# Transformer block: windowed attention and gated delta rule, merged, then FFN

A Trainium2 kernel in raw Bass, and a series of changes to it. Each change is traced through the code, then its result is given.

The kernel runs one block over 1024 tokens of width 1024: a norm, projections, a gated delta-rule path and a windowed attention path, their merge, a feed-forward stage, a per-layer-embedding stage and a final norm. Weight blocks are streamed by DMA into the two buffers `raw[0]` and `raw[1]`; the scalar engine copies each block into `w_hi` or `dw_hi` and gpsimd subtracts to make `w_lo` or `dw_lo`, so that three matmul products per step recover the precision of the split operands. Five engine streams are written by hand, with every SBUF buffer at a fixed address and every dependency between engines carried by a counting semaphore. `raw_loaded`, `hi_made` and `lo_made` order the weight ring, `acc_ready` and `acc_read` order the two projection accumulators, and `x_loaded`, `norm_hi` and `norm_lo` order the first normalised input.

## The inputs

The reference program's inputs, by name, type and shape:

~~~text
x: float32 [1, 1024, 1024]
p: float32 [1, 1, 1024, 256]
g_mix: float32 [1, 1024]
w_in: float32 [1, 1024, 5640]
conv_w: float32 [1, 4, 1536]
a_log: float32 [1, 4]
dt_bias: float32 [1, 4]
rel_bias: float32 [1, 8, 257]
w_onorm: float32 [1, 128]
w_branch_a: float32 [1, 512, 1024]
w_branch_b: float32 [1, 512, 1024]
w_out: float32 [1, 1024, 1024]
g_ffn: float32 [1, 1024]
w_gate_up: float32 [1, 1024, 5632]
w_down: float32 [1, 2816, 1024]
g_ple: float32 [1, 1024]
w_ple_gate: float32 [1, 1024, 1024]
w_ple_proj: float32 [1, 256, 1024]
g_final: float32 [1024]
~~~

## The kernel

This version passes the check below. Parts that the changes do not touch are left out, as marked.

~~~python
import numpy as np
import concourse.bass as bass
from concourse import mybir
from contextlib import ExitStack
S, D, P = 1024, 1024, 128
KT = D // P
HALF = 512
TOK_TILES = S // P
CHUNK = 64
A_HEADS, A_DIM, LOOKBACK, REL_CLIP = 8, 64, 8, 128
PAIRS = A_HEADS // 2
WINDOW = 5 * P
B_HEADS, B_DIM = 4, 128
CONV = 4
D_FF = 2816
GROUPS = D_FF // (2 * P)
EPS = 1e-6
NEG = -1e30
C_IDENT, C_ONES, C_CUM, C_CHUNK, C_MASK, C_LEVEL = 0, 128, 256, 384, 512, 640
LEVELS = (1, 2, 4, 8, 16, 32)
C_EPS = C_LEVEL + 128 * len(LEVELS)
C_QKS = C_EPS + 1
N_CONST = C_QKS + 12
P_GMIX, P_GFFN, P_GPLE, P_GFIN, P_CONV = 0, 8, 16, 24, 32
P_ONORM = P_CONV + 12 * CONV
P_ALOG, P_DTB = P_ONORM + 1, P_ONORM + 5
N_PARAM = P_ONORM + 9
BLK_A, BLK_G, BLK_M = 13, 29, 45
BLK_O = BLK_M + 8
BLK_F = BLK_O + 8
BLK_P = BLK_F + 6 * GROUPS
N_BLK = BLK_P + 2 + 16
JOB_A, JOB_G, JOB_M = BLK_A, BLK_G, BLK_M
JOB_O = JOB_M + 2 * 8
JOB_F = JOB_O + 8
JOB_T = JOB_F + 4 + 12 * (GROUPS - 1)
JOB_P = JOB_T + 8
FILL_B = (1, 4, 2) + (2, 2) * 4 + (1, 2) + (1, 1, 1, 2, 1)
FILL_A = (4, 3, 3, 3, 3, 3, 3, 3, 2, 2, 2, 2, 2, 2, 2, 2, 2, 2, 3)
def ffn_jobs(i):
    if isinstance(i, int) and i == 0:
        return [JOB_F + c for c in range(4)], []
    base = JOB_F + 4 + (i - 1) * 12
    return [base + 3 * c for c in range(4)], [base + 3 * (n // 2) + 1 + n % 2 for n in range(8)]
def ple_block(m):
    return BLK_P + m + (2 if m else 0)
def cuts(counts):
    ends = [sum(counts[:n + 1]) for n in range(len(counts))]
    return list(zip([0] + ends, ends))
def hybrid_block(nc, x_t, p_t, blocks, consts_d, params_d, bias_d, out_t, spill):
    f32, f32r = mybir.dt.float32, mybir.dt.float32r
    ALU, ACT, AX = mybir.AluOpType, mybir.ActivationFunctionType, mybir.AxisListType
    ds = bass.ds
    ctx = ExitStack()
    with ctx:
        BASE = 16512
        K = 1024
        def at(name, shape, dt, offset):
            return nc.alloc_sbuf_tensor_at(name, shape, dt, offset=BASE + offset)
        def sem(name):
            return ctx.enter_context(nc.semaphore(name))
# ... lines 62 to 73 left out
        yb_lo = at("yb_lo", [P, 4, S], f32r, 112 * K)
        h2_hi = at("h2_hi", [P, 8, S], f32r, 64 * K)
        h2_lo = at("h2_lo", [P, 8, S], f32r, 96 * K)
        mixb = at("mixb", [P, 12, S], f32, 96 * K)
        x_sb = at("x_sb", [P, 8, S], f32, 128 * K)
        raw = [at(f"raw{s}", [P, 1024], f32, 160 * K + 4 * K * s) for s in range(2)]
        w_hi = [at(f"w_hi{s}", [P, 8, P], f32r, 168 * K + 8 * K * s) for s in range(2)]
        w_lo = [at(f"w_lo{s}", [P, 8, P], f32r, 172 * K + 8 * K * s) for s in range(2)]
        consts = at("consts", [P, N_CONST], f32, 184 * K)
        params = at("params", [P, N_PARAM], f32, 190 * K)
        rstd = at("rstd", [P, S], f32, 191 * K)
        tmp = [at(f"tmp{n}", [P, HALF], f32, 195 * K + 2 * K * n) for n in range(6)]
        off = [207 * K]
        def tiny(name, n, dt=f32):
            off[0] += 32
            return at(name, [P, n], dt, off[0] - 32)
        nmax = tiny("nmax", 4)
        psum_row = tiny("psum_row", 4)
        rsum = tiny("rsum", 4)
        rate_a = tiny("rate_a", 4)
        assert off[0] <= 212848
        sq = [at(f"sq{n}", [P, S], f32, 64 * K + 4 * K * n) for n in range(2)]
        sumsq = at("sumsq", [P, S], f32, 72 * K)
        sumsq2 = at("sumsq2", [P, S], f32, 203 * K)
        convin = at("convin", [P, S + 4], f32, 76 * K)
        conv = [at(f"conv{n}", [P, S], f32, 81 * K + 4 * K * n) for n in range(2)]
        lnb = at("lnb", [P, S], f32, 89 * K)
        inv_l2 = at("inv_l2", [P, S], f32, 64 * K)
        sqv = [at(f"sqv{n}", [P, S], f32, 68 * K + 4 * K * n) for n in range(2)]
        spots = [144 * K + 2 * K * n for n in range(8)] + [64 * K + 2 * K * n for n in range(16)]
        spot = iter(spots)
        def four(name):
            return at(name, [P, 4, P], f32, next(spot))
# ... lines 107 to 144 left out
        def heads(a):
            return a.unsqueeze(1).to_broadcast([P, 4, P])
        acc = [ctx.enter_context(nc.psum_tensor(f"acc{n}", [P, HALF], f32)) for n in range(2)]
        pair_a = ctx.enter_context(nc.psum_tensor("pair_a", [P, 1024], f32))
        pair_b = ctx.enter_context(nc.psum_tensor("pair_b", [P, 1024], f32))
        one = [ctx.enter_context(nc.psum_tensor(f"one{n}", [P, HALF], f32)) for n in range(2)]
        def bank(n):
            t = (pair_a, pair_a, pair_b, pair_b, one[0], one[1])[n]
            c = (0, HALF, 0, HALF, 0, 0)[n]
            return t[:, c:c + HALF]
        def bank4(n):
            return bank(n).rearrange("p (h i) -> p h i", h=4)
        def sems(names):
            return [sem(n) for n in names.split()]
        params_loaded, smalls_loaded, hi_made, lo_made, acc_ready = sems(
            "params_loaded smalls_loaded hi_made lo_made acc_ready")
        x_loaded = [sem(f"x_loaded{k}") for k in range(8)]
        raw_loaded = [sem(f"raw_loaded{s}") for s in range(2)]
        acc_read = [sem(f"acc_read{s}") for s in range(2)]
        norm_hi, norm_lo, sq_made, sq_added, stat_ready, rstd_ready = sems(
            "norm_hi norm_lo sq_made sq_added stat_ready rstd_ready")
        sq0_made, sq0_added = sems("sq0_made sq0_added")
        conv_done, silu_done, l2_sq, l2_sum, l2_ln, l2_inv, l2_done = sems(
            "conv_done silu_done l2_sq l2_sum l2_ln l2_inv l2_done")
        bd_rows_made, bd_ready, bd_scaled, bd_ln, rate_made, g_made, gc_ready, gc_read, gc_made = sems(
            "bd_rows_made bd_ready bd_scaled bd_ln rate_made g_made gc_ready gc_read gc_made")
        (tiles_in, gb_made, gcb_ready, kk_ready, tok_ready, gamb_made, dtmp_made, dec_made, aT_made, qg_made, vtok_made,
         keys_made, tt0_made, t0_ready, t0_made, aoff_made, n_ready, n_made, tn_ready, t_updated, tt_ready, tt_updated,
         wk_ready, nwk_made, wv_ready, w_made, o_ready, ds_ready, state_made, o_made) = sems(
            "tiles_in gb_made gcb_ready kk_ready tok_ready gamb_made dtmp_made dec_made aT_made qg_made vtok_made "
            "keys_made tt0_made t0_ready t0_made aoff_made n_ready n_made tn_ready t_updated tt_ready tt_updated "
            "wk_ready nwk_made wv_ready w_made o_ready ds_ready state_made o_made")
        bias_loaded = [sem(f"bias_loaded{q}") for q in range(2)]
        spilled = [sem(f"spilled{s}") for s in range(2)]
        gates_loaded = [sem(f"gates_loaded{s}") for s in range(2)]
        (qkv_loaded, z_loaded, vt_ready, vt_made, sc_ready, sc_read, max_made, pr_made, prT_ready, prT_made, oa_ready,
         ya_norm, yT_ready, yT_hi, yT_lo) = sems(
            "qkv_loaded z_loaded vt_ready vt_made sc_ready sc_read max_made pr_made prT_ready prT_made oa_ready ya_norm "
            "yT_ready yT_hi yT_lo")
        o_sq, o_sum, o_ln, o_inv, o_normed, z_silu, yb_made, yb_h, yb_l = sems(
            "o_sq o_sum o_ln o_inv o_normed z_silu yb_made yb_h yb_l")
        gate_sig, merged_made, mg_h, mg_l = sems("gate_sig merged_made mg_h mg_l")
        f_silu, f_scaled, f_hi, f_lo = sems("f_silu f_scaled f_hi f_lo")
        p_loaded, p_hi, p_lo, pg_sig, x4_made, out_made, out_stored = sems(
            "p_loaded p_hi p_lo pg_sig x4_made out_made out_stored")
        class Num:
            def __init__(self, reg, step, base):
                self.reg, self.step, self.base = reg, step, base
            def __add__(self, n):
                return Num(self.reg, self.step, self.base + n)
            @property
            def parity(self):
                return self.base % 2
            @property
            def value(self):
                return self.base if self.reg is None else self.reg * self.step + self.base
            @property
            def turn(self):
                return self.base // 2 if self.reg is None else self.reg * (self.step // 2) + self.base // 2
        def num(n):
            return Num(None, 0, n)
        def tile_job(t, c):
            return num(JOB_A + 1 + c + 2 * t) if isinstance(t, int) else Num(t, 2, JOB_A + 1 + c)
        def lin(reg, step, base):
            return base if reg is None else reg * step + base
        def flat(t):
            return t[:, :, :].rearrange("p a b -> p (a b)")
        def half_of(h):
            return slice(h * HALF, (h + 1) * HALF)
        def settle(eng):
            eng.wait_ge(smalls_loaded, 16)
        def split_hi(act, n, dst, free):
            act.wait_ge(raw_loaded[n.parity], (n.turn + 1) * 16)
            if free is not None:
                act.wait_ge(acc_ready, free)
            nc.scalar.activation(dst, raw[n.parity][:, :], ACT.Copy).then_inc(hi_made, 1)
        def split_lo(pool, n, dst, hi):
            pool.wait_ge(hi_made, (n + 1).value)
            nc.gpsimd.tensor_tensor(dst, raw[n.parity][:, :], hi.bitcast(f32), ALU.subtract).then_inc(lo_made, 1)
        def fetch_hi(act, n, free):
            split_hi(act, n, flat(w_hi[n.parity]), free)
        def fetch_lo(pool, n):
            split_lo(pool, n, flat(w_lo[n.parity]), flat(w_hi[n.parity]))
        def fetch_down_hi(act, n, g, free):
            for r in range(2):
                split_hi(act, n + r, dw_hi[g][:, r, :], free)
        def fetch_down_lo(pool, n, g):
            for r in range(2):
                split_lo(pool, n + r, dw_lo[g][:, r, :], dw_hi[g][:, r, :])
        def project(pe, job, w, src, ks, block_no=None, source_wait=None, between=None):
            for half in range(2):
                project_half(pe, job, w, src, ks, half, half, block_no if half == 0 else None,
                             source_wait if half == 0 else None)
                if half == 0 and between is not None:
                    between()
        def project_half(pe, job, w, src, ks, bank_no, half, block_no=None, source_wait=None):
            if block_no is not None:
                pe.wait_ge(lo_made, (block_no + 1).value)
            if not (isinstance(job, int) and job == 0):
                pe.wait_ge(acc_read[bank_no], job)
            for n, (kw, kx) in enumerate(ks):
                if source_wait is not None:
                    source_wait(n)
                for a, b in ((0, 0), (0, 1), (1, 0)):
                    last = nc.tensor.matmul(acc[bank_no][:, :], w[a](kw), src[b][:, kx, half_of(half)],
                                            start=(n == 0 and a == b), stop=(n == len(ks) - 1 and a == 1))
            last.then_inc(acc_ready, 1)
        def fill(pe, jobs, cut):
            for s in range(*cut):
                n, half, k = jobs[s // 16], s % 16 // 8, s % 8
                if s % 16 == 0:
                    pe.wait_ge(lo_made, (n + 1).value)
                if k == 0:
                    pe.wait_ge(acc_read[half], n.value)
# ... lines 259 to 261 left out
                if k == 7:
                    last.then_inc(acc_ready, 1)
        def spills(jobs):
            return jobs * 16 + 16
        def stage_out(dve, n, half):
            dve.wait_ge(spilled[n.parity], spills((n + -JOB_A).turn))
            job_done(dve, n.value, half)
            nc.vector.tensor_tensor(stage[n.parity][:, half_of(half)], acc[half][:, :], rstd[:, half_of(half)],
                                    ALU.mult).then_inc(acc_read[half], 1)
        def ring(n):
            return (lambda k: w_hi[n.parity][:, k, :]), (lambda k: w_lo[n.parity][:, k, :])
        def down_w(g, j):
            return (lambda r: dw_hi[g][:, r, j * P:(j + 1) * P]), (lambda r: dw_lo[g][:, r, j * P:(j + 1) * P])
        ALL = [(k, k) for k in range(8)]
        hx, h2x, mgx = (h_hi, h_lo), (h2_hi, h2_lo), (mg_hi, mg_lo)
        def job_done(eng, job, half):
            eng.wait_ge(acc_ready, job * 2 + (half + 1))
        def evacuated(eng, job, half):
            eng.wait_ge(acc_read[half], job + 1)
        def stat_sum(pe, ss):
            for half in range(2):
                last = nc.tensor.matmul(pair_a[:, half_of(half)], ones, ss[:, half_of(half)], start=True, stop=True)
            last.then_inc(stat_ready, 1)
        def stat_rstd(act, n, scratch):
            act.wait_ge(stat_ready, n)
            nc.scalar.activation(scratch[:, :], pair_a[:, :], ACT.Ln, bias=eps_col, scale=1.0 / D)
            act.drain()
            nc.scalar.activation(rstd[:, :], scratch[:, :], ACT.Exp, scale=-0.5).then_inc(rstd_ready, 1)
        def residual_hi(act, job, j, half, gcol, count):
            act.wait_ge(acc_read[half], job + 1)
            nc.scalar.activation(h2_hi[:, j, half_of(half)], x_sb[:, j, half_of(half)], ACT.Copy,
                                 scale=params[:, gcol + j:gcol + j + 1]).then_inc(norm_hi, 1)
            squares(act, j, half, count)
        def squares(act, j, half, count):
            c = count + 2 * j + half
            if c >= 4:
                act.wait_ge(sq_added, c - 3)
            nc.scalar.activation(tmp[c % 4][:, :], x_sb[:, j, half_of(half)], ACT.Square).then_inc(sq_made, 1)
        def residual_lo(dve, j, half, gcol, count):
            dve.wait_ge(norm_hi, count + 2 * j + half + 1)
            nc.vector.scalar_tensor_tensor(h2_lo[:, j, half_of(half)], x_sb[:, j, half_of(half)],
                                           params[:, gcol + j:gcol + j + 1],
                                           h2_hi[:, j, half_of(half)].bitcast(f32), ALU.mult, ALU.subtract
                                           ).then_inc(norm_lo, 1)
        def add_squares(pool, j, half, count):
            c = count + 2 * j + half
            pool.wait_ge(sq_made, c + 1)
            if j == 0:
                nc.gpsimd.tensor_copy(sumsq2[:, half_of(half)], tmp[c % 4][:, :]).then_inc(sq_added, 1)
            else:
                pool.wait_ge(sq_added, c - 1)
                nc.gpsimd.tensor_tensor(sumsq2[:, half_of(half)], sumsq2[:, half_of(half)], tmp[c % 4][:, :],
                                        ALU.add).then_inc(sq_added, 1)
        fill_b, fill_a = cuts(FILL_B), cuts(FILL_A)
        FETCH_STEP = [max(0, [e > 16 * c for s, e in fill_a].index(True)) for c in range(3)]
        HALF_STEP = [[e >= 8 * (h + 1) for s, e in fill_a].index(True) for h in range(6)]
        HALF_PLACE = [[e >= 8 * (h + 1) for s, e in fill_b].index(True) for h in range(4)]
        block = ctx.enter_context(nc.Block())
        @block.sync
        def _(sp):
            sp.dma_start(params[:, :], params_d).then_inc(params_loaded, 16)
            for k in range(8):
                sp.dma_start(x_sb[:, k, :], x_t[k]).then_inc(x_loaded[k], 16)
                if k == 0:
                    sp.dma_start(raw[0][:, :], blocks[0]).then_inc(raw_loaded[0], 16)
            sp.dma_start(raw[1][:, :], blocks[1]).then_inc(raw_loaded[1], 16)
            sp.dma_start(consts[:, :], consts_d).then_inc(smalls_loaded, 16)
            def load(i, s):
                sp.wait_ge(lo_made, i * 2 + (s - 1))
                src = blocks[ds(i * 2 + s, 1)].rearrange("a p n -> (a p) n")
                sp.dma_start(raw[s][:, :], src).then_inc(raw_loaded[s], 16)
            def store(n):
                for half in range(2):
                    sp.wait_ge(acc_read[half], (n + 1).value)
                dst = spill[ds((n + -JOB_A).value, 1)].rearrange("a p n -> (a p) n")
                sp.dma_start(dst, stage[n.parity][:, :]).then_inc(spilled[n.parity], 16)
            with sp.Fori(1, (JOB_A + 3) // 2) as i:
                load(i, 0)
                load(i, 1)
            with sp.Fori((JOB_A + 3) // 2, (JOB_M + 3) // 2) as i:
                for s in range(2):
                    load(i, s)
                    store(Num(i, 2, s - 3))
            with sp.Fori((JOB_M + 3) // 2, N_BLK // 2) as i:
                load(i, 0)
                load(i, 1)
            if N_BLK % 2:
                sp.wait_ge(lo_made, N_BLK - 2)
                sp.dma_start(raw[(N_BLK - 1) % 2][:, :], blocks[N_BLK - 1]).then_inc(raw_loaded[(N_BLK - 1) % 2], 16)
            for m in range(16):
                cols = half_of(m // 8)
                sp.wait_ge(out_made, m + 1)
                sp.dma_start(out_t[m % 8, :, cols], out_sb[:, m % 8, cols]).then_inc(out_stored, 16)
            sp.wait_ge(out_stored, 16 * 16)
        @block.gpsimd
        def _(pool):
            g = nc.gpsimd
            fetch_lo(pool, num(0))
            fetch_lo(pool, num(1))
            with pool.Fori(1, 7) as i:
                fetch_lo(pool, Num(i, 2, 0))
                fetch_lo(pool, Num(i, 2, 1))
            fetch_lo(pool, num(BLK_A + 1))
            with pool.Fori(0, TOK_TILES) as t:
                n = Num(t, 2, BLK_A + 1)
                pool.wait_ge(aT_made, t + 1)
                for m in range(5):
                    g.tensor_tensor(aoff[m][:, :, :], aT[:, :, :], heads(level[m + 1]), ALU.mult
                                    ).then_inc(aoff_made, 1)
                fetch_lo(pool, n + 1)
                fetch_lo(pool, n + 2)
            def load(dst, row, ready):
                settle(pool)
                src = spill[row] if isinstance(row, int) else spill[ds(row, 1)].rearrange("a p n -> (a p) n")
                pool.dma_start(dst[:, :], src).then_inc(ready, 16)
            for s in range(2):
                pool.wait_ge(spilled[s], spills(8))
            pool.wait_ge(o_made, 8)
            pool.wait_ge(state_made, 16)
            def load_bias(p):
                if p >= 2:
                    pool.wait_ge(sc_read, 16 * (p - 1))
                for hh in range(2):
                    pool.dma_start(biast[p % 2][hh][:, :], bias_d[2 * p + hh]).then_inc(bias_loaded[p % 2], 16)
            for c, dst in ((2, va), (0, qa[0]), (1, ka[0])):
                load(dst, c, qkv_loaded)
# ... lines 388 to 390 left out
            for p in range(PAIRS):
                pool.wait_ge(vt_ready, p + 1)
                for c, dst in enumerate((qa[1 - p % 2], ka[1 - p % 2], va)):
                    load(dst, p * 3 + 3 + c, qkv_loaded)
# ... lines 395 to 397 left out
                for c in (1, 2):
                    fetch_lo(pool, num(BLK_G + 4 + 3 * p + c))
            pool.wait_ge(oa_ready, 64)
            load(z_sb[3], 15, z_loaded)
            fetch_lo(pool, num(BLK_M))
# ... lines 403 to 408 left out
            def merge(i, ahead):
                for q in range(2):
                    fetch_lo(pool, Num(i, 2, BLK_M + q + 1))
                    if ahead:
                        pool.wait_ge(acc_read[1], i * 4 + (JOB_M + 2 * q + 2))
                        for c in range(2):
                            load(gate_sb[q][c], i * 4 + (20 + 2 * q + c), gates_loaded[q])
# ... lines 416 to 436 left out
            group(0, None, 0, 0)
            with pool.Fori(0, 4) as i:
                group(1, i, 1, 2)
                group(2, i, 0, 2)
            group(9, None, 1, 0)
            group(10, None, 0, 0)
            for j in range(8):
                for half in range(2):
                    add_squares(pool, j, half, 16)
            fetch_down_lo(pool, num(BLK_P + 1), 1)
            fetch_lo(pool, num(ple_block(1)))
            for m in range(15):
                if m:
                    fetch_lo(pool, num(ple_block(m + 1)))
                pool.wait_ge(sq_made, 33 + m)
                half = half_of(m // 8)
                if m % 8 == 0:
                    g.tensor_copy(sumsq2[:, half], tmp[m % 2][:, :]).then_inc(sq_added, 1)
                else:
                    pool.wait_ge(sq_added, 32 + m)
                    g.tensor_tensor(sumsq2[:, half], sumsq2[:, half], tmp[m % 2][:, :], ALU.add).then_inc(sq_added, 1)
        @block.scalar
        def _(act):
            A = nc.scalar.activation
            act.wait_ge(params_loaded, 16)
            A(rate_a[:, :], params[:, P_ALOG:P_ALOG + 4], ACT.Exp).then_inc(rate_made, 1)
            for k in range(8):
                act.wait_ge(x_loaded[k], 16)
                A(h_hi[:, k, :], x_sb[:, k, :], ACT.Copy, scale=params[:, P_GMIX + k:P_GMIX + k + 1]
                  ).then_inc(norm_hi, 1)
                if k == 0:
                    fetch_hi(act, num(0), None)
            fetch_hi(act, num(1), None)
            for k in range(8):
                if k >= 2:
                    act.wait_ge(sq0_added, k - 1)
                A(sq[k % 2][:, :], x_sb[:, k, :], ACT.Square).then_inc(sq0_made, 1)
            act.wait_ge(smalls_loaded, 16)
            stat_rstd(act, 1, lnb)
            def l2_inverse(n):
                idx = n.value
                act.wait_ge(l2_sum, idx + 1)
                A(lnb[:, :], (pair_a, pair_b)[n.parity][:, :], ACT.Ln, bias=eps_col).then_inc(l2_ln, 1)
                act.drain()
                if not (isinstance(idx, int) and idx == 0):
                    act.wait_ge(l2_done, idx)
                A(inv_l2[:, :], lnb[:, :], ACT.Exp, scale=-0.5).then_inc(l2_inv, 1)
            def conv_step(n, sq_job, inverse_prev):
                j = n.value
# ... lines 486 to 489 left out
                settle(act)
                A(mixb[:, (n + -1).value, :], conv[n.parity][:, :], ACT.Silu).then_inc(silu_done, 1)
                if sq_job:
                    act.drain()
                    A(sqv[(n + -5).parity][:, :], mixb[:, (n + -1).value, :], ACT.Square).then_inc(l2_sq, 1)
            fetch_hi(act, num(2), 2)
            for j in range(1, 6):
                conv_step(num(j), j > 4, False)
                if j == 3:
                    act.wait_ge(bd_scaled, 1)
                    A(sp_a[:, :, :], gates8[:, :, 0:4], ACT.Exp, scale=-1.0)
                    A(sp_b[:, :, :], gates8[:, :, 4:8], ACT.Exp, scale=-1.0)
                    act.drain()
                    A(sp_b[:, :, :], sp_b[:, :, :], ACT.Ln, bias=1.0).then_inc(bd_ln, 1)
            fetch_hi(act, num(8), 7 * 2)
            act.wait_ge(conv_done, 6)
            A(mixb[:, 5, :], conv[0][:, :], ACT.Silu).then_inc(silu_done, 1)
            act.drain()
            act.wait_ge(gc_ready, 1)
            A(gam[:, :], one[1][:, 0:32], ACT.Exp)
            A(neg_gc[:, :], one[1][:, 0:32], ACT.Copy, scale=-1.0).then_inc(gc_read, 1)
            act.wait_ge(gc_made, 1)
            A(kds[:, :], gdiff[:, :], ACT.Exp).then_inc(gc_read, 1)
            A(sqv[1][:, :], mixb[:, 5, :], ACT.Square).then_inc(l2_sq, 1)
            with act.Fori(3, 5) as i:
                conv_step(Num(i, 2, 1), True, True)
# ... lines 516 to 518 left out
            def tile_in(t):
                tok = ds(t * P, P)
                settle(act)
                A(kn[:, :, :], mixb[:, 4:8, tok], ACT.Copy).then_inc(tiles_in, 1)
                A(vn[:, :, :], mixb[:, 0:4, tok], ACT.Copy).then_inc(tiles_in, 1)
            def tile_gamma(t):
                act.wait_ge(gcb_ready, t + 1)
                A(gamb[:, :, :], bank4(3), ACT.Exp).then_inc(gamb_made, 1)
            def tile_decay(t):
                act.wait_ge(dtmp_made, t + 1)
                settle(act)
                for h in range(4):
                    last = A(decT[:, h, :], dtmp[:, h, :], ACT.Exp, bias=neg_gc[:, ds(t * 4 + h, 1)])
                last.then_inc(dec_made, 1)
# ... lines 533 to 626 left out
            def sigmoids(q, count):
                act.wait_ge(gates_loaded[q], count)
                for c in range(2):
                    A(gate_sb[q][c][:, :], gate_sb[q][c][:, :], ACT.Sigmoid).then_inc(gate_sig, 1)
            def merge(i, q, ahead=True):
                n, j = Num(None if isinstance(i, int) else i, 2, BLK_M + q + (2 * i if isinstance(i, int) else 0)), i * 2 + q
                fetch_hi(act, n + 1, i * 8 + (2 * JOB_M + 4 * q))
                if ahead:
                    sigmoids(1 - q, i * 32 + (32 + 32 * q))
                for half in range(2):
                    act.wait_ge(merged_made, j * 2 + (half + 1))
                    settle(act)
                    A(mg_hi[:, j, half_of(half)], prod[0][:, half_of(half)], ACT.Copy).then_inc(mg_h, 1)
# ... lines 640 to 689 left out
            group(10, None, 0, 0)
            act.wait_ge(acc_ready, 2 * JOB_T)
            act.dma_start(p_raw[:, :, :], p_t.rearrange("k p n -> p k n")).then_inc(p_loaded, 16)
            for j in range(8):
# ... lines 694 to 703 left out
            def final_rstd(half):
                act.wait_ge(stat_ready, 4 + half)
                A(sumsq2[:, half_of(half)], pair_a[:, half_of(half)], ACT.Ln, bias=eps_col, scale=1.0 / D)
                act.drain()
                A(rstd[:, half_of(half)], sumsq2[:, half_of(half)], ACT.Exp, scale=-0.5).then_inc(rstd_ready, 1)
            for m in range(16):
                if 0 < m < 15:
# ... lines 711 to 716 left out
                act.wait_ge(sq_added, 31 + m)
                A(tmp[m % 2][:, :], x_sb[:, m % 8, half_of(m // 8)], ACT.Square).then_inc(sq_made, 1)
            final_rstd(1)
        @block.vector
        def _(dve):
            V = nc.vector
            TTs, STT, TS = V.tensor_tensor, V.scalar_tensor_tensor, V.tensor_scalar
            dve.wait_ge(params_loaded, 16)
            V.memset(convin[:, 0:4], 0.0)
            for k in range(8):
                dve.wait_ge(norm_hi, k + 1)
                STT(h_lo[:, k, :], x_sb[:, k, :], params[:, P_GMIX + k:P_GMIX + k + 1],
                    h_hi[:, k, :].bitcast(f32), ALU.mult, ALU.subtract).then_inc(norm_lo, 1)
            dve.wait_ge(smalls_loaded, 16)
            for k in range(8):
                if k:
                    dve.wait_ge(sq0_added, k)
                dve.wait_ge(sq0_made, k + 1)
                if k == 0:
                    V.tensor_copy(sumsq[:, :], sq[0][:, :]).then_inc(sq0_added, 1)
                else:
                    TTs(sumsq[:, :], sumsq[:, :], sq[k % 2][:, :], ALU.add).then_inc(sq0_added, 1)
                if k in (2, 7):
                    job_done(dve, 0, k // 7)
                    V.tensor_copy(bd_rows[:, half_of(k // 7)], acc[k // 7][0:8, :]).then_inc(acc_read[k // 7], 1)
            def l2_scale(idx, job, inverse=inv_l2):
                dve.wait_ge(l2_inv, idx + 1)
                STT(mixb[:, job, :], mixb[:, job, :], consts[:, ds(C_QKS + job, 1)] if not isinstance(job, int)
                    else consts[:, C_QKS + job:C_QKS + job + 1], inverse[:, :], ALU.mult, ALU.mult).then_inc(l2_done, 1)
# ... lines 746 to 766 left out
            dve.wait_ge(rstd_ready, 1)
            TTs(bd_rows[:, :], bd_rows[:, :], rstd[0:8, :], ALU.mult).then_inc(bd_rows_made, 1)
            def column(a, t):
                return a[:, ds(t * 4, 4)].unsqueeze(2).to_broadcast([P, 4, P])
            def tile_log(t):
                TTs(gb[:, :, :], heads(ones), column(g_log, t), ALU.mult).then_inc(gb_made, 1)
            def tile_masked(t):
                dve.wait_ge(gcb_ready, t + 1)
                dve.wait_ge(gamb_made, t + 1)
                TTs(dtmp[:, :, :], bank4(3), heads(decay_mask), ALU.add).then_inc(dtmp_made, 1)
            for j in range(1, 7):
                conv_step(num(j), False)
                if j == 2:
                    dve.drain()
                    dve.wait_ge(bd_ready, 1)
                    V.tensor_copy(gates8[:, :, :], one[0][:, 0:64].rearrange("p (t c) -> p t c", t=8))
                    dve.drain()
# ... lines 784 to 786 left out
                    g4 = g_log[:, :].rearrange("p (t c) -> p t c", t=8)
                    b4 = beta[:, :].rearrange("p (t c) -> p t c", t=8)
                    TS(g4, gates8[:, :, 4:8], 0.0, None, ALU.max)
                    TS(b4, gates8[:, :, 4:8], -1.0, None, ALU.mult)
                    dve.drain()
                    TTs(gates8[:, :, 4:8], gates8[:, :, 4:8], b4, ALU.max).then_inc(bd_scaled, 1)
                if j == 4:
                    dve.wait_ge(bd_ln, 1)
                    TS(b4, sp_a[:, :, :], 1.0, None, ALU.add)
                    TTs(g4, g4, sp_b[:, :, :], ALU.add)
                    dve.drain()
                    V.reciprocal(beta[:, :], beta[:, :])
                    dve.wait_ge(rate_made, 1)
                    rate = rate_a[:, :].unsqueeze(1).to_broadcast([P, 8, 4])
                    STT(g4, g4, -1.0, rate, ALU.mult, ALU.mult).then_inc(g_made, 1)
            tile_log(0)
            for s in range(2):
                V.memset(stage[s][:, 0:1], 0.0).then_inc(spilled[s], 16)
            dve.wait_ge(gc_ready, 1)
            dve.wait_ge(gc_read, 1)
            V.tensor_copy(gdiff[:, :], one[1][:, 32:64])
            dve.drain()
            TTs(gdiff[:, :], gdiff[:, :], one[1][:, 0:32], ALU.subtract).then_inc(gc_made, 1)
            with dve.Fori(3, 6) as i:
                conv_step(Num(i, 2, 1), True)
                conv_step(Num(i, 2, 2), True)
            tile_masked(0)
            V.memset(state[0][:, :, :], 0.0).then_inc(state_made, 1)
            stage_out(dve, num(JOB_A), 0)
            l2_scale(6, 10)
            l2_scale(7, 11, conv[1])
            stage_out(dve, num(JOB_A), 1)
            dve.wait_ge(gc_read, 2)
            def tile(t, last_tile):
                jobs = [tile_job(t, c) for c in range(2)]
                tok = ds(t * P, P)
                def stage_ended(*places):
                    for h in range(4):
                        if HALF_PLACE[h] in places:
                            stage_out(dve, jobs[h // 2], h % 2)
# ... lines 827 to 838 left out
                dve.drain()
                TTs(TT[:, :, :], heads(ident), TT[:, :, :], ALU.subtract).then_inc(tt0_made, 1)
                TTs(pT_[:, :, :], bank4(2), decT[:, :, :], ALU.mult)
                dve.wait_ge(tok_ready, t + 1)
                TTs(gk[:, :, :], bank4(3), column(gam, t), ALU.mult)
                TTs(kdec[:, :, :], bank4(3), column(kds, t), ALU.mult).then_inc(keys_made, 1)
                stage_ended(0, 1, 2)
                dve.wait_ge(t0_made, t + 1)
                for n in range(5):
                    dve.wait_ge(tn_ready, t * 5 + (n + 1))
                    TTs(T[:, :, :], T[:, :, :], bank4(1), ALU.subtract).then_inc(t_updated, 1)
                    dve.wait_ge(tt_ready, t * 5 + (n + 1))
                    V.tensor_copy(TT[:, :, :], bank4(2)).then_inc(tt_updated, 1)
                    stage_ended(3 + 2 * n, 4 + 2 * n)
                    if n == 3 and not last_tile:
                        tile_log(t + 1)
                stage_ended(13, 14)
                for c in range(2):
                    r = slice(c * CHUNK, (c + 1) * CHUNK)
                    dve.wait_ge(wv_ready, t * 2 + (c + 1))
                    TTs(w_[r, :, :], bank4(4)[r, :, :],
                        beta[r, ds(t * 4, 4)].unsqueeze(2).to_broadcast([CHUNK, 4, P]), ALU.mult).then_inc(w_made, 1)
                    if c == 1 and last_tile:
                        stage_ended(17)
                        continue
                    dve.wait_ge(ds_ready, t * 2 + (c + 1))
                    for h in range(4):
                        last = STT(state[1 - c][:, h, :], state[c][:, h, :], g_end[:, c, h:h + 1], bank4(0)[:, h, :],
                                   ALU.mult, ALU.add)
                    last.then_inc(state_made, 1)
                    if c == 0 and not last_tile:
                        tile_masked(t + 1)
                    stage_ended(*((15, 16), (17,))[c])
            with dve.Fori(0, TOK_TILES - 1) as t:
                tile(t, False)
            tile(TOK_TILES - 1, True)
            for c in range(4):
                if c in (0, 2):
                    stage_out(dve, num(JOB_G + 1), c // 2)
                dve.wait_ge(o_inv, c + 1)
                STT(mixb[:, 8 + c, :], mixb[:, 8 + c, :], params[:, P_ONORM:P_ONORM + 1], oinv[c % 2][:, :],
                    ALU.mult, ALU.mult).then_inc(o_normed, 1)
            for half in range(2):
                stage_out(dve, num(JOB_G + 2), half)
            with dve.Fori(0, 2) as i:
                for q in range(2):
                    p = i * 2 + q
                    dve.wait_ge(bias_loaded[q], i * 32 + 32)
                    for u in range(19):
                        b, base = u % 2, p * 16
                        if u < 16:
                            width = P * min(u // 2 + 1, 5)
                            dve.wait_ge(sc_ready, base + (u + 1))
                            if u >= 2:
                                dve.wait_ge(pr_made, base + (u - 1))
                            STT(sc[b][:, :width], pair_a[:, :width], A_DIM ** -0.5,
                                biast[q][u % 2][:, WINDOW - width:], ALU.mult, ALU.add).then_inc(sc_read, 1)
                            dve.drain()
                            V.tensor_reduce(nmax[:, b:b + 1], sc[b][:, :width], AX.X, ALU.max, negate=True
                                            ).then_inc(max_made, 1)
                        if 2 <= u < 18:
                            v, vb = u - 2, u % 2
                            tt = v // 2
                            dve.wait_ge(oa_ready, base + (v + 1))
                            V.reciprocal(rsum[:, vb:vb + 1], psum_row[:, v % 4:v % 4 + 1])
                            dve.drain()
                            if tt >= 2:
                                dve.wait_ge(yT_ready, p * 8 + (tt - 1))
                            TS(ytok[tt % 2][:, (v % 2) * 64:(v % 2) * 64 + 64], one[vb][:, 0:64], rsum[:, vb:vb + 1],
                               None, ALU.mult).then_inc(ya_norm, 1)
                        if u >= 4 and u % 2 == 0:
                            tt = (u - 4) // 2
                            dve.wait_ge(yT_hi, p * 8 + (tt + 1))
                            TTs(ya_lo[:, p, tt * P:(tt + 1) * P], one[1][:, P:2 * P],
                                ya_hi[:, p, tt * P:(tt + 1) * P].bitcast(f32), ALU.subtract).then_inc(yT_lo, 1)
                        for h in range(6):
                            if HALF_STEP[h] == u:
                                stage_out(dve, Num(i, 6, JOB_G + 3 + 3 * q + h // 2), h % 2)
            def gated(c):
                dve.wait_ge(z_silu, c + 1)
                TTs(mixb[:, 8 + c, :], mixb[:, 8 + c, :], z_sb[c][:, :], ALU.mult).then_inc(yb_made, 1)
            def gated_lo(c):
                dve.wait_ge(yb_h, c + 1)
                TTs(yb_lo[:, c, :], mixb[:, 8 + c, :], yb_hi[:, c, :].bitcast(f32), ALU.subtract).then_inc(yb_l, 1)
            gated(0)
            gated(1)
# ... lines 925 to 956 left out
            def residual(job, j, half):
                job_done(dve, job, half)
                TTs(x_sb[:, j, half_of(half)], x_sb[:, j, half_of(half)], acc[half][:, :], ALU.add
                    ).then_inc(acc_read[half], 1)
# ... lines 961 to 1012 left out
            def finish(j, half):
                STT(out_sb[:, j, half_of(half)], x_sb[:, j, half_of(half)], params[:, P_GFIN + j:P_GFIN + j + 1],
                    rstd[:, half_of(half)], ALU.mult, ALU.mult).then_inc(out_made, 1)
# ... lines 1016 to 1038 left out
            def l2_sums(n):
                idx = n.value
                pe.wait_ge(l2_sq, idx + 1)
                if not (isinstance(idx, int) and idx < 2):
                    pe.wait_ge(l2_ln, idx + -1)
                for half in range(2):
                    last = mm((pair_a, pair_b)[n.parity][:, half_of(half)], ones, sqv[n.parity][:, half_of(half)],
                              start=True, stop=True)
                last.then_inc(l2_sum, 1)
            def sum_x():
                pe.wait_ge(smalls_loaded, 16)
                pe.wait_ge(sq0_added, 8)
                stat_sum(pe, sumsq)
# ... lines 1052 to 1069 left out
            def tile_cumulate(t):
                pe.wait_ge(gb_made, t + 1)
                for h in range(4):
                    last = mm(bank4(3)[:, h, :], gb[:, h, :], cum, start=True, stop=True)
                last.then_inc(gcb_ready, 1)
# ... lines 1075 to 1111 left out
                def turn():
                    for h in range(4):
                        last = tr(bank4(2)[:, h, :], T[:, h, :], ident)
                    last.then_inc(tt_ready, 1)
# ... lines 1116 to 1251 left out
            def residual_in(k, count):
                if k == 7:
                    sum_residual(count)
                pe.wait_ge(norm_lo, count - 8 + 2 * k + 2)
            def final_sum(half):
                pe.wait_ge(sq_added, 40 if half == 0 else 47)
                last = mm(pair_a[:, half_of(half)], ones, sumsq2[:, half_of(half)], start=True, stop=(half == 0))
                if half:
                    pe.wait_ge(sq_made, 48)
                    last = mm(pair_a[:, half_of(half)], ones, tmp[1][:, :], start=False, stop=True)
                last.then_inc(stat_ready, 1)
            def sum_residual(count):
                pe.wait_ge(sq_added, count)
                stat_sum(pe, sumsq2)
# ... lines 1266 to 1315 left out
def kernel(**inputs):
# ... lines 1317 to 1322 left out
    def col_blocks(w):
        k, n = w.shape[0] // P, w.shape[1] // P
        return w.reshape(k, P, n, P).transpose(2, 1, 0, 3).reshape(n, P, k * P)
# ... lines 1326 to 1359 left out
    aps = [nc.dram_tensor(n, v.shape, mybir.dt.float32, kind="ExternalInput").ap() for n, v in arrays.items()]
    aps.append(nc.dram_tensor("out_t", (8, P, S), mybir.dt.float32, kind="ExternalOutput").ap())
    aps.append(nc.dram_tensor("spill", (JOB_M - JOB_A, P, S), mybir.dt.float32, kind="Internal").ap())
# ... lines 1363 to 1366 left out
~~~

## The check

Each version is built for the chip and then run in the instruction-level simulator with its race detector on. The run must end, and the outputs must be finite and agree with the reference within bounds. A version can fail by a data race (a PSUM bank conflict among them), a semaphore race, a deadlock, NaN or inf, wrong values, a read of memory that it has not written, or a refusal by the build. The simulator fills memory that was never written with NaN and refuses most reads of bytes that still belong to an earlier tile.

## Change 1, to the kernel above

This one passes the check and is taken as given; some later changes start from it.

~~~diff
--- before.py
+++ after.py
@@ -32,11 +32,11 @@
 N_BLK = BLK_P + 2 + 16
 JOB_A, JOB_G, JOB_M = BLK_A, BLK_G, BLK_M
 JOB_O = JOB_M + 2 * 8
+FILL_B = (1, 4, 2) + (2, 2) * 4 + (1, 2) + (1, 1, 1, 2, 1)
+FILL_A = (4, 3, 3, 3, 3, 3, 3, 3, 2, 2, 2, 2, 2, 2, 2, 2, 2, 2, 3)
 JOB_F = JOB_O + 8
 JOB_T = JOB_F + 4 + 12 * (GROUPS - 1)
 JOB_P = JOB_T + 8
-FILL_B = (1, 4, 2) + (2, 2) * 4 + (1, 2) + (1, 1, 1, 2, 1)
-FILL_A = (4, 3, 3, 3, 3, 3, 3, 3, 2, 2, 2, 2, 2, 2, 2, 2, 2, 2, 3)
 def ffn_jobs(i):
     if isinstance(i, int) and i == 0:
         return [JOB_F + c for c in range(4)], []
@@ -90,7 +90,7 @@
         nmax = tiny("nmax", 4)
         psum_row = tiny("psum_row", 4)
         rsum = tiny("rsum", 4)
-        rate_a = tiny("rate_a", 4)
+        neg_a = tiny("neg_a", 4)
         assert off[0] <= 212848
         sq = [at(f"sq{n}", [P, S], f32, 64 * K + 4 * K * n) for n in range(2)]
         sumsq = at("sumsq", [P, S], f32, 72 * K)
@@ -156,8 +156,9 @@
             return bank(n).rearrange("p (h i) -> p h i", h=4)
         def sems(names):
             return [sem(n) for n in names.split()]
-        params_loaded, smalls_loaded, hi_made, lo_made, acc_ready = sems(
-            "params_loaded smalls_loaded hi_made lo_made acc_ready")
+        bd_rows_made = sem("bd_rows_made")
+        params_loaded = sem("params_loaded")
+        smalls_loaded, hi_made, lo_made, acc_ready = sems("smalls_loaded hi_made lo_made acc_ready")
         x_loaded = [sem(f"x_loaded{k}") for k in range(8)]
         raw_loaded = [sem(f"raw_loaded{s}") for s in range(2)]
         acc_read = [sem(f"acc_read{s}") for s in range(2)]
@@ -166,19 +167,19 @@
         sq0_made, sq0_added = sems("sq0_made sq0_added")
         conv_done, silu_done, l2_sq, l2_sum, l2_ln, l2_inv, l2_done = sems(
             "conv_done silu_done l2_sq l2_sum l2_ln l2_inv l2_done")
-        bd_rows_made, bd_ready, bd_scaled, bd_ln, rate_made, g_made, gc_ready, gc_read, gc_made = sems(
-            "bd_rows_made bd_ready bd_scaled bd_ln rate_made g_made gc_ready gc_read gc_made")
+        bd_ready, bd_scaled, bd_ln, neg_a_made, g_made, gc_ready, gc_read, gc_made = sems(
+            "bd_ready bd_scaled bd_ln neg_a_made g_made gc_ready gc_read gc_made")
         (tiles_in, gb_made, gcb_ready, kk_ready, tok_ready, gamb_made, dtmp_made, dec_made, aT_made, qg_made, vtok_made,
-         keys_made, tt0_made, t0_ready, t0_made, aoff_made, n_ready, n_made, tn_ready, t_updated, tt_ready, tt_updated,
-         wk_ready, nwk_made, wv_ready, w_made, o_ready, ds_ready, state_made, o_made) = sems(
+         keys_made, tt0_made, t0_ready, t0_made, aoff_made, n_ready, n_made, tn_ready, t_updated, tt_ready, tt_updated, wk_ready, nwk_made,
+         wv_ready, w_made, o_ready, ds_ready, state_made, o_made) = sems(
             "tiles_in gb_made gcb_ready kk_ready tok_ready gamb_made dtmp_made dec_made aT_made qg_made vtok_made "
-            "keys_made tt0_made t0_ready t0_made aoff_made n_ready n_made tn_ready t_updated tt_ready tt_updated "
-            "wk_ready nwk_made wv_ready w_made o_ready ds_ready state_made o_made")
-        bias_loaded = [sem(f"bias_loaded{q}") for q in range(2)]
+            "keys_made tt0_made t0_ready t0_made aoff_made n_ready n_made tn_ready t_updated tt_ready tt_updated wk_ready nwk_made "
+            "wv_ready w_made o_ready ds_ready state_made o_made")
+        bias_loaded = sems("bias_loaded0 bias_loaded1")
         spilled = [sem(f"spilled{s}") for s in range(2)]
         gates_loaded = [sem(f"gates_loaded{s}") for s in range(2)]
-        (qkv_loaded, z_loaded, vt_ready, vt_made, sc_ready, sc_read, max_made, pr_made, prT_ready, prT_made, oa_ready,
-         ya_norm, yT_ready, yT_hi, yT_lo) = sems(
+        (qkv_loaded, z_loaded, vt_ready, vt_made, sc_ready, sc_read, max_made, pr_made, prT_ready, prT_made, oa_ready, ya_norm,
+         yT_ready, yT_hi, yT_lo) = sems(
             "qkv_loaded z_loaded vt_ready vt_made sc_ready sc_read max_made pr_made prT_ready prT_made oa_ready ya_norm "
             "yT_ready yT_hi yT_lo")
         o_sq, o_sum, o_ln, o_inv, o_normed, z_silu, yb_made, yb_h, yb_l = sems(
@@ -446,7 +447,7 @@
             fetch_down_lo(pool, num(BLK_P + 1), 1)
             fetch_lo(pool, num(ple_block(1)))
             for m in range(15):
-                if m:
+                if 0 < m < 15:
                     fetch_lo(pool, num(ple_block(m + 1)))
                 pool.wait_ge(sq_made, 33 + m)
                 half = half_of(m // 8)
@@ -459,7 +460,7 @@
         def _(act):
             A = nc.scalar.activation
             act.wait_ge(params_loaded, 16)
-            A(rate_a[:, :], params[:, P_ALOG:P_ALOG + 4], ACT.Exp).then_inc(rate_made, 1)
+            A(neg_a[:, :], params[:, P_ALOG:P_ALOG + 4], ACT.Exp).then_inc(neg_a_made, 1)
             for k in range(8):
                 act.wait_ge(x_loaded[k], 16)
                 A(h_hi[:, k, :], x_sb[:, k, :], ACT.Copy, scale=params[:, P_GMIX + k:P_GMIX + k + 1]
@@ -796,9 +797,8 @@
                     TTs(g4, g4, sp_b[:, :, :], ALU.add)
                     dve.drain()
                     V.reciprocal(beta[:, :], beta[:, :])
-                    dve.wait_ge(rate_made, 1)
-                    rate = rate_a[:, :].unsqueeze(1).to_broadcast([P, 8, 4])
-                    STT(g4, g4, -1.0, rate, ALU.mult, ALU.mult).then_inc(g_made, 1)
+                    dve.wait_ge(neg_a_made, 1)
+                    STT(g4, g4, -1.0, neg_a[:, :].unsqueeze(1).to_broadcast([P, 8, 4]), ALU.mult, ALU.mult).then_inc(g_made, 1)
             tile_log(0)
             for s in range(2):
                 V.memset(stage[s][:, 0:1], 0.0).then_inc(spilled[s], 16)
@@ -876,8 +876,9 @@
                 if c in (0, 2):
                     stage_out(dve, num(JOB_G + 1), c // 2)
                 dve.wait_ge(o_inv, c + 1)
-                STT(mixb[:, 8 + c, :], mixb[:, 8 + c, :], params[:, P_ONORM:P_ONORM + 1], oinv[c % 2][:, :],
-                    ALU.mult, ALU.mult).then_inc(o_normed, 1)
+                last = STT(mixb[:, 8 + c, :], mixb[:, 8 + c, :], params[:, P_ONORM:P_ONORM + 1], oinv[c % 2][:, :],
+                           ALU.mult, ALU.mult)
+                last.then_inc(o_normed, 1)
             for half in range(2):
                 stage_out(dve, num(JOB_G + 2), half)
             with dve.Fori(0, 2) as i:
~~~

## Change 2, on top of change 1

~~~diff
--- before.py
+++ after.py
@@ -83,7 +83,8 @@
         params = at("params", [P, N_PARAM], f32, 190 * K)
         rstd = at("rstd", [P, S], f32, 191 * K)
         tmp = [at(f"tmp{n}", [P, HALF], f32, 195 * K + 2 * K * n) for n in range(6)]
-        off = [207 * K]
+        small = 207 * K
+        off = [small]
         def tiny(name, n, dt=f32):
             off[0] += 32
             return at(name, [P, n], dt, off[0] - 32)
@@ -459,6 +460,8 @@
         @block.scalar
         def _(act):
             A = nc.scalar.activation
+            for k in range(8):
+                act.dma_start(x_sb[:, k, :], x_t[k]).then_inc(x_loaded[k], 16)
             act.wait_ge(params_loaded, 16)
             A(neg_a[:, :], params[:, P_ALOG:P_ALOG + 4], ACT.Exp).then_inc(neg_a_made, 1)
             for k in range(8):
~~~

The change adds, at the head of the scalar engine's stream, eight DMAs from x_t into x_sb that increment x_loaded, and names the offset small. Two things are to be checked: whether all writes to each slice of x_sb are ordered against each other and against its readers, and whether x_loaded[k] at 16 means that slice k has fully landed.

Sync still runs `sp.dma_start(x_sb[:, k, :], x_t[k]).then_inc(x_loaded[k], 16)` for k from 0 to 7, with no wait in front of it. Scalar now issues the same eight copies before its first wait, `act.wait_ge(params_loaded, 16)`. Each slice thus has two DMA writers on two queues. The Trainium skill's DMA page says that DMAs from different issuing engines interleave on the same 16 engines and that only a waited completion semaphore orders them. Neither queue waits on `x_loaded[k]` before its copy, so already for slice 0 the two writes are unordered. Both carry the same bytes, so that overlap alone would leave the same values on a chip.

From the opening loads `x_loaded[k]` now collects 32, while scalar's reader waits for 16. With 128 partitions each copy uses 16 engines, and eight completions from each copy also make 16, with half the engines' data possibly not landed. That second fault could give wrong data on a chip, but it needs the reader's wait, which scalar reaches only after issuing its loads. The pair of unordered writes is met before it.

Verdict: it fails with a data race.

Result: the version failed with a data race.

~~~text
RaceCondition: Single-core race (core 0)
WRITE(x_sb_69) without proper synchronization with prior op WRITE(x_sb_69) that updates x_loaded0 to 16, but this WRITE only waited on x_loaded0 >= 0. Both are SDMA packets (numbered per (queue, engine) ring, over the whole run, in the order their producers registered them): prior is packets on HWDGE queue of Activation (qActDynamicHW) engines 0,1,2,3,4,5,6,7,8,9,10,11,12,13,14,15 (#0 on engine 0); current is packets on HWDGE queue of SP (qSPDynamicHW) engines 0,1,2,3,4,5,6,7,8,9,10,11,12,13,14,15 (#1 on engine 0): different DMA queues, and nothing but a waited semaphore orders packets across  [cut]
[cut]
~~~

## Change 3, on top of change 1

~~~diff
--- before.py
+++ after.py
@@ -321,10 +321,8 @@
         @block.sync
         def _(sp):
             sp.dma_start(params[:, :], params_d).then_inc(params_loaded, 16)
-            for k in range(8):
-                sp.dma_start(x_sb[:, k, :], x_t[k]).then_inc(x_loaded[k], 16)
-                if k == 0:
-                    sp.dma_start(raw[0][:, :], blocks[0]).then_inc(raw_loaded[0], 16)
+            sp.dma_start(raw[0][:, :], blocks[0]).then_inc(raw_loaded[0], 16)
+            sp.wait_ge(x_loaded[4], 16)
             sp.dma_start(raw[1][:, :], blocks[1]).then_inc(raw_loaded[1], 16)
             sp.dma_start(consts[:, :], consts_d).then_inc(smalls_loaded, 16)
             def load(i, s):
@@ -459,6 +457,8 @@
         @block.scalar
         def _(act):
             A = nc.scalar.activation
+            for k in range(8):
+                act.dma_start(x_sb[:, k, :], x_t[k]).then_inc(x_loaded[k], 16)
             act.wait_ge(params_loaded, 16)
             A(neg_a[:, :], params[:, P_ALOG:P_ALOG + 4], ACT.Exp).then_inc(neg_a_made, 1)
             for k in range(8):
~~~

The change moves the eight x_sb loads from the sync queue to the scalar queue and makes sync wait on x_loaded[4] before loading raw[1] and consts. Two things are to be checked: whether the wait on x_loaded[4] can be met without anything sync issues after it, and whether each x_loaded[k] still receives exactly one load's 16 before its slice is read.

Sync issues the `params` load and the `raw[0]` load, then stops at `sp.wait_ge(x_loaded[4], 16)`. The increment it needs comes from scalar's fifth `act.dma_start`. Scalar's eight DMAs stand at the head of its stream, ahead of `act.wait_ge(params_loaded, 16)`, so no wait precedes them. Scalar's next needs, `params_loaded` and `raw_loaded[0]`, come from loads that sync issued before its own wait. `raw_loaded[1]` and `smalls_loaded` are filled after it, and scalar asks for them only behind the x loads. No circle can close.

Sync's loop over `x_sb` is gone, so in these opening loads each `x_loaded[k]` receives a single 16, from one DMA of slice k. The Trainium skill's DMA page says that the full 16 means all data landed. Scalar's Copy reads slice k behind `act.wait_ge(x_loaded[k], 16)`, and its later Square follows that wait in the same stream. Vector's STT reads the slice behind `dve.wait_ge(norm_hi, k + 1)`, which that Copy increments. Every first read therefore finds its slice complete.

Verdict: it passes the check.

Result: the version passed the check.

## Change 4, on top of change 3

~~~diff
--- before.py
+++ after.py
@@ -83,7 +83,8 @@
         params = at("params", [P, N_PARAM], f32, 190 * K)
         rstd = at("rstd", [P, S], f32, 191 * K)
         tmp = [at(f"tmp{n}", [P, HALF], f32, 195 * K + 2 * K * n) for n in range(6)]
-        off = [207 * K]
+        small = 207 * K
+        off = [small]
         def tiny(name, n, dt=f32):
             off[0] += 32
             return at(name, [P, n], dt, off[0] - 32)
@@ -355,7 +356,6 @@
         @block.gpsimd
         def _(pool):
             g = nc.gpsimd
-            fetch_lo(pool, num(0))
             fetch_lo(pool, num(1))
             with pool.Fori(1, 7) as i:
                 fetch_lo(pool, Num(i, 2, 0))
@@ -728,6 +728,9 @@
                 dve.wait_ge(norm_hi, k + 1)
                 STT(h_lo[:, k, :], x_sb[:, k, :], params[:, P_GMIX + k:P_GMIX + k + 1],
                     h_hi[:, k, :].bitcast(f32), ALU.mult, ALU.subtract).then_inc(norm_lo, 1)
+                if k == 0:
+                    dve.wait_ge(hi_made, 1)
+                    TTs(flat(w_lo[0]), raw[0][:, :], flat(w_hi[0]).bitcast(f32), ALU.subtract).then_inc(lo_made, 1)
             dve.wait_ge(smalls_loaded, 16)
             for k in range(8):
                 if k:
~~~

The change moves the low split of block 0 from gpsimd's fetch_lo to a vector subtraction placed after the first h_lo step, and names the offset small. Two things are to be checked: whether the vector's wait on hi_made covers both raw[0] and w_hi[0], and whether lo_made at 1 implies that w_lo[0] is written, with vector and gpsimd both incrementing it.

`hi_made` is incremented by scalar's `split_hi`, first for block 0. That call waits for `raw_loaded[0]` at 16, copies `raw[0]` into `w_hi[0]` and increments on the Copy. Vector's `dve.wait_ge(hi_made, 1)` therefore covers both inputs of the subtraction.

`lo_made` now has two producers. Vector adds one for block 0, and gpsimd, which starts at `fetch_lo(pool, num(1))`, adds one for block 1 once `hi_made` is 2. Scalar reaches 2 through `fetch_hi(act, num(1), None)`, behind only `params_loaded`, the `x_loaded` waits and `raw_loaded`; nothing there waits on vector. If vector is held back, gpsimd's increment takes `lo_made` from 0 to 1 while `w_lo[0]` is unwritten.

The tensor engine's guard in `project_half`, `pe.wait_ge(lo_made, (block_no + 1).value)`, asks for 1 for block 0. Either increment meets it, and gpsimd's is not ordered behind that wait. Sync's `load(1, 0)` also asks for 1 and could refill `raw[0]` before vector reads it. The value 1 no longer stands for block 0.

Verdict: it fails with a semaphore race.

Result: the version failed with a semaphore race.

~~~text
SemaphoreRace: Pool (I-310) increments semaphore 104:lo_made from 1 to 2 and is not ordered after PE (I-4678)'s wait for it >= 1, which can be met by DVE (I-2449) (incremented it to 1) and also by this update: on hardware the wait may pass after either.
~~~
